# A change to a kernel

A Trainium2 kernel in raw Bass. Each change is traced through the code before it is run; then its result is given, and at the end why.

## The inputs

From the reference program:

~~~python
D_MODEL = 1024
BATCH = 1
SEQ = 512
DEPTH = 2
N_A = DEPTH // 2
N_B = DEPTH - N_A
HEAD_DIM = 64
MEM_LEN = 256
N_MEM_HEADS = 4
MEM_WIDTH = N_MEM_HEADS * HEAD_DIM
MIX_WIDTH = D_MODEL - MEM_WIDTH
CONV_CH = MIX_WIDTH
CONV_WIDTH = 31
N_FOX_HEADS = MIX_WIDTH // HEAD_DIM
D_FF = 2816
FFN_CONV_WIDTH = 3
BLOCK_Q = 128
RMS_EPS = 1e-6
LN_EPS = 1e-5
GRID_W = 64
CHUNK = 128
Q_BLOCK = 128
D_A = D_MODEL // 2
H_A = 8
HD_A = D_A // H_A
D_B = D_MODEL // 2
H_B = D_B // HEAD_DIM
KV_HEADS = 2
Q_PER_KV = H_B // KV_HEADS
D_KV = KV_HEADS * HEAD_DIM
ROPE_AXIS_DIM = HEAD_DIM // 2
ROPE_THETA = 10000.0
EPS = 1e-6
SPLITS = (D_A, D_A, D_A, D_B, D_KV, D_KV, D_B)
D_IN = sum(SPLITS)
D_MIX = D_A + D_B
_drawn_inputs = setup_inputs
def setup_inputs(seed=0):
    out = dict(first_inputs(seed))
    for name, value in second_inputs(seed + 1).items():
        if name != "x":
            out[name + "_2"] = value
    return out
def setup_inputs(seed=0):
    import zlib
    import numpy as np
    out = dict(_drawn_inputs(seed))
    spreads = {}
    factors = {'ln_b': 2.724, 'g_mem': 6.029, 'ln_a_b_2': 3.948, 'q_norm_g_2': 8.0, 'k_norm_g_2': 8.0}
    for name, (base, spread) in spreads.items():
        noise = np.random.default_rng([zlib.crc32(name.encode()), seed]).standard_normal(out[name].shape)
        drawn = base * np.exp(spread * noise) if base else spread * noise
        out[name] = __import__('jax').numpy.asarray(drawn.astype(out[name].dtype))
    for name, factor in factors.items():
        out[name] = (out[name] * factor).astype(out[name].dtype)
    return out
~~~

## The kernel

This version passes the check below. Parts that the changes do not touch are left out, as marked.

~~~python
from contextlib import ExitStack
import concourse.bass as bass
from concourse import mybir
P = 128
T = 512
TM = 256
D = 1024
KT = D // P
HD = 64
MIX = 768
MT = MIX // P
CW = 31
Q = 32
NQ = P // Q
# ... lines 15 to 20 left out
QT = T // P
UNIT = KT * P
SLOTS = 4
LINE = 256
# ... lines 25 to 28 left out
DA = 512
AT = DA // P
CAUSAL = Q * QT * (QT + 1) // 2
# ... lines 32 to 37 left out
DOWN_UNITS = DOWN_PER_TILE * KT
U_MEM0 = 0
U_QM0 = U_MEM0 + 4
U_GLU = U_QM0 + 2
# ... lines 42 to 45 left out
U_B = U_DN0 + DOWN_UNITS
QM_UNIT, Q_UNIT, F_UNIT = 0, 2, 2 + MT
K_UNIT = (9, 10, 12, 14, 16, 18)
V_UNIT = (11, 13, 15, 17, 19, 20)
B_UNITS = F_UNIT + 1 + 2 * MT
# ... lines 51 to 55 left out
ATT_FIRST = 9
# ... lines 57 to 62 left out
UNITS = U_IN2 + 2 * L2_UNITS
# ... lines 64 to 71 left out
    at = 0
# ... lines 73 to 87 left out
        self.sem, self.engine, self.n, self.at = sem, engine, 0, 0
# ... lines 89 to 97 left out
def two_blocks(nc, wstream, xT, memT, params, consts, rope, wsT, sbT, post_rows, out):
# ... lines 99 to 105 left out
    with ctx:
        start = (nc.sbuf_base + 31) // 32 * 32
        cursor = [start]
        def put(name, shape, dt, at=None):
            size = 4 if dt != bf16 else 2
            for n in shape[1:]:
                size *= n
            size = (size + 31) // 32 * 32
            where = cursor[0] if at is None else at
            if at is None:
                cursor[0] += size
            return nc.alloc_sbuf_tensor_at(name, shape, dt, offset=where)
# ... lines 118 to 124 left out
        fs_at = cursor[0]
# ... lines 126 to 130 left out
        prob = [put(f"prob{i}", [P, 2, T], f32, fs_at + i * 2 * T * 4) for i in range(2)]
# ... lines 132 to 146 left out
        nmax = put("nmax", [P, 4], f32)
        rsum = put("rsum", [P, 4], f32)
# ... lines 149 to 158 left out
        h0 = cursor[0] + (xs_at - cursor[0]) % LINE
# ... lines 160 to 172 left out
        ident, ones, mask = cst[:, 0:P], cst[:, P:2 * P], cst[:, 2 * P:3 * P]
# ... lines 174 to 191 left out
        qm0 = take("qm0", [P, 2, T])
        mem_kv0 = take("mem_kv0", [P, 4, TM])
        vm0 = take("vm0", [P, 2, TM])
# ... lines 195 to 200 stand in the diff
        diag = [take(f"diag{i}", [P, max(PE_TAPS), Q]) for i in range(2)]
        chain = [take(f"chain{i}", [P, T]) for i in range(2)]
        take = region()
# ... lines 204 to 216 left out
        prob_m = [put(f"prob_m{i}", [P, NQ, T], f32, at) for i, at in enumerate((pt1_at + 8 * NQ * CAUSAL, fs_at))]
# ... lines 218 to 249 left out
        def probs_of(batch):
            return prob_c[0] if batch % 2 == 0 else prob_c[1] if batch == 1 else prob_c[2]
# ... lines 252 to 257 left out
        banks = ctx.enter_context(nc.psum_tensor("banks", [P, 8, T], f32))
        two_banks = [banks[:, 2 * i:2 * i + 2, :] for i in range(4)]
        bank = [two_banks[i // 2][:, i % 2, :] for i in range(8)]
# ... lines 261 to 287 left out
        def sem(name):
            return ctx.enter_context(nc.semaphore(name))
# ... lines 290 to 304 left out
        acc_free = sem("acc_free")
# ... lines 306 to 317 left out
        dve_did = sem("dve_did")
# ... lines 319 to 333 left out
        vt_down = sem("vt_down")
        at_s = sem("at_s")
        at_max = sem("at_max")
        at_exp = sem("at_exp")
        at_inv = sem("at_inv")
        at_p = sem("at_p")
        at_t = sem("at_t")
        at_pt_even = sem("at_pt_even")
# ... lines 342 to 347 stand in the diff
        swap_in = [sem(f"swap_in{i}") for i in range(2)]
        turned_p = sem("turned_p")
        f_act = sem("f_act")
# ... lines 351 to 371 left out
        o_down = sem("o_down")
# ... lines 373 to 384 left out
        attentions = []
        def attention(name, heads, causal, q_of, k_of, v_of, pt, keys, gates, tile0, read, banks=tight):
# ... lines 387 to 397 left out
        def pt_of(a, p):
            return a.pts[(a.p0 + p) % len(a.pts)]
# ... lines 400 to 403 left out
        def half(h):
            return slice(HD * (h % 2), HD * (h % 2) + HD)
        def mem_attention(name, qm, kv, vm, pt, read, banks=tight):
# ... lines 407 to 413 left out
        att_m0 = mem_attention("m0", qm0, mem_kv0, vm0, [pt0], lambda p: (o_down, p + 1), spaced)
        att_m1 = mem_attention("m1", qm1, mem_kv1, vm1, pt1, lambda p: (o_down, 2 + p + 1), spaced)
# ... lines 416 to 430 left out
        def keys_of(a, qt):
            return (qt + 1) * P if a.causal else a.keys
# ... lines 433 to 445 left out
        def b_block(i):
            return (att_m1, i) if i < att_m1.n else (att_f, i - att_m1.n)
        B_BLOCKS = att_m1.n + att_f.n
        def mem_pair(i):
            return {7: 0, 15: 1}.get(i)
        def fox_pair(i, after):
            p, rest = divmod(i - att_m1.n - QT - after, QT)
            return p if rest == 0 and 0 <= p < MT - 2 else None
        FOX_UNITS = [j for j in range(B_UNITS) if j in K_UNIT or j in V_UNIT]
        def a_steps(j, k):
# ... lines 456 to 463 stand in the diff
            NORMS += [(f"pre{l}", 0, D, EPS_2), (f"ln{l}", AT, DA, EPS_2)]
        norm_at = {}
        count = 0
# ... lines 467 to 482 left out
        VT_M0, VT_M1, VT_F, VT_C0, VT_C1, VT_END = 0, 2, 4, 4 + MT, 5 + MT, 6 + MT
        block = ctx.enter_context(nc.Block())
        @block.sync
        def _(sp):
            def weights(u):
                if u >= SLOTS:
                    sp.wait_ge(unit_lo, u - SLOTS + 1)
                sp.dma_start(raw[u % SLOTS][:], wstream[u]).then_inc(unit_in[u % SLOTS], 16)
            def x_tiles(i):
                sp.dma_start(x[:, 2 * i:2 * i + 2, :], xT[:, 2 * i:2 * i + 2, :]).then_inc(x_in[i], 16)
            weights(0)
            sp.dma_start(par[:, 0:FIRST_PARAMS], params[:, 0:FIRST_PARAMS]).then_inc(gains_in, 16)
            for i in range(4):
                sp.dma_start(memx[:, 2 * i:2 * i + 2, :], memT[:, 2 * i:2 * i + 2, :]).then_inc(mem_in[i], 16)
# ... lines 497 to 504 left out
            sp.dma_start(par[:, FIRST_PARAMS:], params[:, FIRST_PARAMS:]).then_inc(params_in, 16)
            sp.dma_start(cst[:], consts).then_inc(consts_in, 16)
            for u in range(SLOTS + 1, 2 * SLOTS):
                weights(u)
            def weight_groups(first, end):
                with sp.Fori(first, end) as g:
                    for s in range(SLOTS):
                        sp.wait_ge(unit_lo, g * SLOTS + s - SLOTS + 1)
                        sp.dma_start(raw[s][:], wstream[g * SLOTS + s]).then_inc(unit_in[s], 16)
            def exchange_mem(p):
                sp.wait_ge(at_p, 2 * (att_m1.i0 + QT * (p + 1)))
                if p:
                    sp.wait_ge(turned_m, p)
                for c in range(NQ):
                    for a in range(NQ):
                        sp.dma_start(swap_m[Q * c:Q * c + Q, a, :],
                                     prob_m[p][Q * a:Q * a + Q, c, :]).then_inc(swap_m_in, 16)
            def exchange_fox(p, groups):
                sp.wait_ge(at_p, 2 * (att_f.i0 + QT * (p + 1)))
                if p:
                    sp.wait_ge(turned_f, 2 * p)
                else:
                    sp.wait_ge(turned_m, 2)
                for c in groups:
# ... lines 529 to 536 stand in the diff
                    weights(u)
                loaded = max(loaded, ahead)
                exchange_mem(p)
            for p in range(MT):
                ahead = U_B + 12 + 5 * p // 3 + 2 * SLOTS
                for u in range(loaded, ahead):
                    weights(u)
                loaded = max(loaded, ahead)
                exchange_fox(p, range(NQ) if p < MT - 1 else range(NQ // 2))
            while loaded % SLOTS:
                weights(loaded)
                loaded += 1
            groups = (U_IN2 + ATT_FIRST + 2 * SLOTS - 1) // SLOTS
            weight_groups(loaded // SLOTS, groups)
            def exchange(l, batch):
                sp.wait_ge(at_p, 2 * (att_g[l].i0 + 2 * batch + 2))
                if batches(l, batch) > 2:
                    sp.wait_ge(turned_p, 2 * (batches(l, batch) - 2))
                for c in range(QT):
                    for a in range(QT):
                        sp.dma_start(swapped(batch, a // 2)[Q * c:Q * c + Q, a % 2, :, :],
                                     probs_of(batch)[Q * a:Q * a + Q, c, :, :]).then_inc(swap_in[batch % 2], 16)
            loaded = groups * SLOTS
            for l in range(2):
                for batch in range(att_g[l].n // 2):
                    ahead = U_IN2 + l * L2_UNITS + ATT_FIRST + 2 * SLOTS - 1 + (3 * batch + 1) // 2
                    for u in range(loaded, min(ahead, UNITS)):
                        weights(u)
                    loaded = max(loaded, min(ahead, UNITS))
                    exchange(l, batch)
            for u in range(loaded, UNITS):
                weights(u)
            for q in range(QT):
                for c in range(2):
                    sp.wait_ge(x_new, x_parts(1, q, c))
                    sp.dma_start(out[:, q, c], o_sb(2 * q + c)).then_inc(out_done, 16)
            sp.wait_ge(out_done, 16 * KT)
        @block.gpsimd
        def _(pool):
# ... lines 576 to 579 left out
                                        SUB).then_inc(unit_lo, 1)
            def scale_block(a, i):
                nk = keys_of(a, i % QT)
                b = a.i0 + i
# ... lines 584 to 596 stand in the diff
                    scale_block(a, i)
            def lows(first, end):
                n = (end - first) // SLOTS
                if n >= 2:
# ... lines 601 to 606 left out
            def diagonals(t):
# ... lines 608 to 610 left out
                nc.gpsimd.tensor_tensor(diag[t % 2][:, 0:n, :], fold.unsqueeze(1).to_broadcast([P, n, Q]),
                                        par[:, w0:w0 + n].unsqueeze(2).to_broadcast([P, n, Q]),
# ... lines 613 to 648 left out
        def _(act):
# ... lines 650 to 678 left out
            def residual(first, name, no, gain, change):
# ... lines 680 to 688 left out
                A(xs_hi[:, KT - 1, :], x[:, KT - 1, :], ACT.Copy, scale=col(gain, KT - 1)).then_inc(split_hi, 1)
                act.wait_ge(split_lo, KT * (no + 1))
                high_for(first + KT - 1)
            def attend(a, hook):
                pairs = a.heads // 2
                for i in range(a.n + 5):
                    if 2 <= i <= a.n + 1:
                        odd_down(a, i - 2)
                    if i < a.n:
                        exponentials(a, i)
                    if i >= 8 and i % QT == 0 and i // QT - 2 < pairs:
                        hook(i // QT - 2)
            def exponentials(a, i):
                nk = keys_of(a, i % QT)
                b = a.i0 + i
                act.wait_ge(at_max, b + 1)
                if a.stacked:
# ... lines 706 to 708 left out
                    if b >= 2:
                        act.wait_ge(at_inv, b - 1)
                    for e in range(2):
                        n = 2 * (b % 2) + e
                        A(probs_of(i // 2)[:, :, 2 * (i % 2) + e, :],
                          a.s[b % len(a.s)][:, e, :].rearrange("p (c k) -> p c k", k=P), ACT.Exp, bias=nmax[:, n:n + 1],
                          scale=head_r[:, 2 * i + e:2 * i + e + 1], accum_out=rsum[:, n:n + 1]).then_inc(at_exp, 1)
                    return
                if a.causal:
                    p, qt = i // QT, i % QT
                    if qt == 0 and p == 1:
                        act.wait_ge(at_o, 2 * att_m1.p0 + 2)
                    if qt == 0 and p >= 2:
                        act.wait_ge(swap_f_in, 16 * NQ * NQ * (p - 1))
                    act.wait_ge(at_inv, b - 1)
                    for e in range(2):
                        n, at = 2 * (b % 2) + e, causal_at(e, qt)
                        A(prob_f[p % 2][:, :, at:at + nk // NQ].rearrange("p c (t k) -> p t c k", k=Q),
# ... lines 727 to 754 stand in the diff
                    A(xs_hi[:, a.tile0 + p, :], a.o[(a.p0 + p) % len(a.o)][:], ACT.Copy).then_inc(split_hi, 1)
                return hook
            def values_down(no, dst, src_bank):
                act.wait_ge(vt_up, no + 1)
                A(dst, src_bank, ACT.Copy).then_inc(vt_down, 1)
            def ffn(l, up, dn, name):
# ... lines 761 to 763 left out
                with act.Fori(0, FT // 2) as g:
                    for j in range(2):
# ... lines 766 to 770 left out
                        for e, (src, dst) in enumerate(((u_g, t_g), (u_v, t_v))):
                            act.wait_ge(acc_free, g * 4 + (acc0 + 2 * j + e + 1))
# ... lines 773 to 775 left out
                            A(dst[:], src[:, 2:T + 2], ACT.Identity, scale=par[:, bass.ds(ch * 3 + (w0 + 2), 1)],
                              bias=par[:, bass.ds(ch + b0, 1)]).then_inc(tap0, 1)
# ... lines 778 to 780 left out
                        A(hid_hi[:, pair, :], t_g[:], ACT.Copy).then_inc(h_hi, 1)
                for m in range(KT):
                    for c in range(DOWN_PER_TILE):
                        high_for(dn + m * DOWN_PER_TILE + c)
                    act.wait_ge(acc_free, accs_before(dn) + m + 1)
                    if l == 0:
                        square(name, m, x[:, m, :])
                        A(xs_hi[:, m, :], x[:, m, :], ACT.Copy, scale=col("g_mix1", m)).then_inc(split_hi, 1)
                    else:
                        square(name, 2 * m, x[:, m, :])
                        square(name, 2 * m + 1, x[:, m, :], scale=col("g_final", m))
                        A(xs_hi[:, m, :], x[:, m, :], ACT.Copy, scale=g_in[:, m:m + 1]).then_inc(split_hi, 1)
# ... lines 793 to 818 left out
            A(sel[:], gate_of, ACT.Copy).then_inc(consts_b, 1)
            for u in range(7, U_GLU + AHEAD):
                high(u)
            def mem_values_down(t):
                act.wait_ge(vt_up, VT_M0 + 2)
                values_down(VT_M0 + t, vm0[:, :, t * P:(t + 1) * P],
                            bank[5][:, t * TM:t * TM + TM].rearrange("p (k c) -> p k c", c=P))
            def parts_down(t):
                if t:
                    act.wait_ge(fold_up, NQ * t)
                for i in range(NQ):
                    act.wait_ge(part_up, NQ * t + i + 1)
                    A(part[i][:], b_part[i][:], ACT.Copy).then_inc(part_down, 1)
            def gate_sigmoid(t):
                act.wait_ge(acc_free, U_GLU + 2 * t + 2)
                A(gate[t % 2][:], gate[t % 2][:], ACT.Sigmoid, bias=col("b_glu", MT + t)).then_inc(gate_ok, 1)
            for j in range(2 * MT):
                high_for(U_GLU + j)
# ... lines 837 to 839 left out
                if j == 2:
                    exponentials(att_m0, 0)
                if j >= 2 and j % 2 == 0:
                    gate_sigmoid(j // 2 - 1)
                if 7 <= j < 12:
                    parts_down(j - 7)
                for k in range(KT):
# ... lines 847 to 854 stand in the diff
                tile_free(XF_A, U_MEM1 - 1, p)
                act.wait_ge(o_down, p + 1)
                A(xs_hi[:, p, :], qm0[:, p, :], ACT.Copy).then_inc(split_hi, 1)
# ... lines 858 to 860 left out
            A(chan_sum[:], bank[2][:], ACT.Copy).then_inc(ln_rows_down, 1)
# ... lines 862 to 867 left out
            A(rstd_ln[:], bank[4][:], ACT.Copy).then_inc(ln_rows_down, 1)
            high_for(U_OUT0)
            for t in range(MT):
# ... lines 871 to 877 left out
                A(xs_hi[:, 2 + t, :], conv[:, t, :], ACT.Copy).then_inc(split_hi, 1)
            residual(U_OUT0, "f0", SP_F0, "g_ffn0", XF_O0)
            ffn(0, U_UP0, U_DN0, "b")
            def kv_high(k):
                tile_free(XF_Q, U_B + F_UNIT - 1, k)
                A(xs_hi[:, k, :], x[:, k, :], ACT.Copy, scale=col("g_kv", k)).then_inc(split_hi, 1)
            def y_high(k):
                tile_free(XF_KV, U_B + B_UNITS - 1, k)
                act.wait_ge(o_down, 2 + k + 1)
                src = qm1[:, k, :] if k < 2 else qf[:, k - 2, :]
                A(xs_hi[:, k, :], src, ACT.Copy).then_inc(split_hi, 1)
            def y_high_late(p):
                act.wait_ge(at_o, 2 * (att_f.p0 + p) + 2)
                tile_free(XF_KV, U_B + B_UNITS - 1, 2 + p)
                A(xs_hi[:, 2 + p, :], att_f.o[0][:], ACT.Copy).then_inc(split_hi, 1)
# ... lines 893 to 935 left out
            for l in range(2):
# ... lines 937 to 955 left out
                def token_norm():
                    for t in range(AT):
# ... lines 958 to 961 left out
                        A(va[:, t, :], va[:, t, :], ACT.Identity, scale=col(f"lna_g{l}", t),
                          bias=col(f"lna_b{l}", t)).then_inc(s_act, 1)
# ... lines 964 to 983 left out
                def squares_of_o(c, q):
# ... lines 985 to 991 left out
                    A((sq_qk, va_tok)[c][:, q, :], (b_first, b_second)[c][q][:], ACT.Square,
                      accum_out=ss[:, n:n + 1]).then_inc(ss_ok, 1)
# ... lines 994 to 1095 left out
        def _(dve):
# ... lines 1097 to 1177 left out
            def residual(first, name, no, gain):
                for m in range(KT):
# ... lines 1180 to 1188 left out
                    V.tensor_tensor(x[:, m, :], x[:, m, :], src[:], ADD).then_inc(acc_free, 1)
# ... lines 1190 to 1194 left out
            def attend(a, hook):
                pairs = a.heads // 2
                for i in range(a.n + 5):
                    if i < a.n:
                        maxima(a, i)
                    if 1 <= i <= a.n:
                        inverses(a, i - 1)
                    if 2 <= i <= a.n + 1:
                        even_down(a, i - 2)
                    if i >= 8 and i % QT == 0 and i // QT - 2 < pairs:
                        hook(i // QT - 2)
            def maxima(a, i):
                nk = keys_of(a, i % QT)
# ... lines 1208 to 1210 left out
                if b >= 2:
                    dve.wait_ge(at_exp, 2 * (b - 1))
                scores_of = a.s[b % len(a.s)][:, :, 0:nk]
                if a.scale_rows:
                    own.link(V.tensor_reduce(nraw[:], scores_of, AX.X, ALU.max, negate=True))
                    V.tensor_scalar(nmax[:, n:n + 1], nraw[:, 0:1], head_r[:, 2 * i:2 * i + 1], None, MUL)
                    V.tensor_scalar(nmax[:, n + 1:n + 2], nraw[:, 1:2], head_r[:, 2 * i + 1:2 * i + 2], None,
                                    MUL).then_inc(at_max, 1)
                else:
                    if a.causal:
                        diagonal = a.s[b % len(a.s)][:, :, nk - P:nk]
                        own.link(V.tensor_tensor(diagonal, diagonal, mask.unsqueeze(1).to_broadcast([P, 2, P]), ADD))
                    V.tensor_reduce(nmax[:, n:n + 2], scores_of, AX.X, ALU.max, negate=True).then_inc(at_max, 1)
            def inverses(a, i):
                b = a.i0 + i
                n = 2 * (b % 2)
                dve.wait_ge(at_exp, 2 * (b + 1))
# ... lines 1228 to 1241 stand in the diff
                    nth = p if no == SP_YA else k
                    dve.wait_ge(split_hi, KT * no + nth + 1)
                    V.tensor_tensor(xs_lo[:, k, :], a.o[(a.p0 + p) % len(a.o)][:], xs_hi[:, k, :].bitcast(f32),
                                    SUB).then_inc(split_lo, 1)
                return hook
            def ffn(l, up, dn, name):
# ... lines 1248 to 1253 left out
                def pair_down(g, j, banks):
                    pair = g * 2 + j
                    n = g * 2 + (pairs0 + j)
                    for e, dst in enumerate((u_g, u_v)):
                        dve.wait_ge(unit_used, g * 4 + (up + 2 * j + e + 1))
                        V.tensor_tensor(dst[:, 2:T + 2], banks[e], rstd[:], MUL).then_inc(acc_free, 1)
# ... lines 1260 to 1305 left out
            def mem_down(dst, j, first, src):
                dve.wait_ge(unit_used, first + j // 2 * 2 + 2)
                V.tensor_tensor(dst[:, j, :], src[:, j % 2 * TM:j % 2 * TM + TM], rstd_m[:], MUL).then_inc(acc_free, 1)
# ... lines 1309 to 1330 left out
            for j in range(2):
                scaled(qm0[:, j, :], U_QM0 + j, factor=HD ** -0.5, bank=bank[2 + j])
# ... lines 1333 to 1343 left out
            def glu_product(t):
                dve.wait_ge(gate_ok, t + 1)
                V.scalar_tensor_tensor(out=glu[:, t, CW - 1:], in0=glu[:, t, CW - 1:], scalar=col("b_glu", t),
# ... lines 1347 to 1353 stand in the diff
                    if tap < 2:
                        own.did(V.tensor_scalar(c, window, weight, None, MUL))
                    else:
                        dve.wait_ge(dve_did, own.n - 1)
                        own.did(V.scalar_tensor_tensor(out=c, in0=window, scalar=weight, in1=c, op0=MUL, op1=ADD))
                    if tap == DVE_TAPS[t] - 1:
                        own.wait()
# ... lines 1361 to 1367 stand in the diff
                for i in ahead:
                    maxima(att_m0, i)
# ... lines 1370 to 1376 stand in the diff
                for k in range(KT):
                    at = KT * (j % 2) + k
# ... lines 1379 to 1391 stand in the diff
                        inverses(att_m0, 1)
                if 8 <= j < 12:
                    conv_finish(j - 8)
                scaled(glu[:, j // 2, CW - 1:] if j % 2 == 0 else gate[j // 2 % 2][:], U_GLU + j,
# ... lines 1396 to 1402 left out
            layer_norm("ln", (0,), conv, MT, bank[2], Q)
            for p in range(2):
                dve.wait_ge(split_hi, KT * SP_YA + p + 1)
                V.tensor_tensor(xs_lo[:, p, :], qm0[:, p, :], xs_hi[:, p, :].bitcast(f32), SUB).then_inc(split_lo, 1)
# ... lines 1407 to 1722 left out
        def _(pe):
            MM = nc.tensor.matmul
# ... lines 1725 to 1728 left out
            def unit(u, a, hi=xs_hi, lo=xs_lo, width=T, first=None, hook=None, g=0, first_sem=None, lead=0,
                     before=(), freed=None, wait_acc=True,
# ... lines 1731 to 1864 left out
            def values_up(no, src, parts):
                if no >= VT_M1:
                    pe.wait_ge(vt_down, no)
# ... lines 1868 to 1871 left out
            def scores(a, i):
                b = a.i0 + i
                p, qt = i // QT, i % QT
                nk = keys_of(a, qt)
                if a.causal and i < 2:
                    pe.wait_ge(at_exp, 2 * att_f.i0)
                elif b >= len(a.s):
                    pe.wait_ge(at_exp, 2 * (b + 1 - len(a.s)))
                dst = a.s[b % len(a.s)]
                if a.stacked:
                    for e in range(2):
                        q = q_stack[p % 2][e][:, qt * P:(qt + 1) * P]
                        MM(dst[:, e, :], q, k_hi[:, e, :], start=True, stop=False)
                        MM(dst[:, e, :], q, k_lo[:, e, :], start=False, stop=True).then_inc(at_s, 1)
                    return
                for e in range(2):
                    h = 2 * p + e
                    last = MM(dst[:, e, 0:nk], a.q_of(h, qt), a.k_of(h, nk), start=True, stop=not a.causal)
                    if not a.causal:
                        last.then_inc(at_s, 1)
                if a.causal:
# ... lines 1893 to 1935 stand in the diff
                unit(up + 1, a0 + 1, hook={KT - 1: lambda: cast(name)})
                unit(up + 2, a0 + 2, wait_acc=False, dst=bank[4])
                unit(up + 3, a0 + 3, wait_acc=False, dst=bank[5])
# ... lines 1939 to 1942 left out
                with pe.Fori(0, 2) as g:
                    for m in range(4):
                        pe.wait_ge(acc_free, g * 4 + (a0 + m - 1))
# ... lines 1946 to 1971 left out
            def conv_fold(t):
# ... lines 1973 to 1975 left out
                for i in range(NQ):
                    MM(b_fold[Q * i:Q * (i + 1), :], fold, part[i][:], start=True, stop=True).then_inc(fold_up, 1)
# ... lines 1978 to 1987 left out
            def first_unit():
                u, dst = U_MEM0, half_bank(bank[4], 0)
                pe.wait_ge(unit_hi, u + 1)
                for k in range(KT):
                    pe.wait_ge(memsplit_hi, k + 1)
                    MM(dst, w_hi[u % SLOTS][:, k, :], mem_hi[:, k, :], start=k == 0, stop=False)
                    pe.wait_ge(memsplit_lo, k + 1)
                    MM(dst, w_hi[u % SLOTS][:, k, :], mem_lo[:, k, :], start=False, stop=False)
                pe.wait_ge(unit_lo, u + 1)
                for k in range(KT):
                    last = MM(dst, w_lo[u % SLOTS][:, k, :], mem_hi[:, k, :], start=False, stop=k == KT - 1)
                last.then_inc(unit_used, 1)
            def half_bank(b, j):
                return b[:, j % 2 * TM:j % 2 * TM + TM]
            def a_step(i):
                if i < att_m0.n:
# ... lines 2004 to 2016 stand in the diff
                    last = MM(dst[rows, :], ones[:, 0:Q], src(t), start=t < NQ, stop=t + NQ >= MT)
                return last
            def ln_sums(first, end):
                pe.wait_ge(conv_down, end)
                return ln_rows(bank[2], lambda t: conv[:, t, :], range(first, end))
            def ln_total():
                pe.wait_ge(ln_rows_down, 1)
                MM(bank[2][:], ones, chan_sum[:], start=True, stop=True).then_inc(sum_up, 1)
# ... lines 2025 to 2027 left out
            def ln_stat():
                pe.wait_ge(ln_rows_down, 2)
                pe.wait_ge(stat_inv, stat_no["ln"])
                for q in range(QT):
                    last = MM(b_mix[:, q:q + 1], rstd_ln[:, q * P:(q + 1) * P], ones[:, 0:1], start=True, stop=True)
# ... lines 2033 to 2043 left out
            def mem_values_up(t):
                pe.wait_ge(acc_free, U_QM0)
                values_up(VT_M0 + t, mem_kv0[:, 2 + t, :], 2)
# ... lines 2047 to 2050 left out
            for j in range(1, 4):
                mem_unit(U_MEM0 + j, half_bank(bank[4 + j // 2], j))
            unit(U_QM0, U_QM0, first=KT * SP_A, before=[(1, lambda: first_stat("mem", sqm_sum, 2))], wait_acc=False,
                 dst=bank[2])
# ... lines 2055 to 2060 stand in the diff
                    before += [(2 + t, lambda t=t: mem_values_up(t)) for t in range(2)]
                    before.append((5, lambda: cast("x")))
                if j == 2:
                    pe.wait_ge(cast_down, cast_no["x"] + 1)
                unit(U_GLU + j, U_GLU + j, before=before, freed=xs_free if j == 2 * MT - 1 else None, wait_acc=j >= 3,
                     dst=bank[6] if j == 2 else None)
# ... lines 2067 to 2075 stand in the diff
            mem_unit(U_MEM1, half_bank(acc[0], 0))
            conv_parts(MT - 1)
            ln_sums(0, MT - 1)
            conv_fold(MT - 1)
            mem_unit(U_MEM1 + 1, half_bank(acc[0], 1),
                     before=[(3, lambda: ln_sums(MT - 1, MT).then_inc(ln_rows_up, 1)), (6, ln_total)])
            mem_unit(U_MEM1 + 2, half_bank(acc[1], 0))
            mem_unit(U_MEM1 + 3, half_bank(acc[1], 1),
                     before=[(2, lambda: ln_squares(0, NQ)),
# ... lines 2085 to 2089 left out
            pe.wait_ge(acc_free, U_OUT0)
# ... lines 2091 to 2101 left out
            def b_step(i):
                if i < B_BLOCKS:
                    a, n = b_block(i)
                    if a is att_m1 and n == 0:
                        pe.wait_ge(acc_free, accs_before(U_B) + Q_UNIT)
# ... lines 2107 to 2109 left out
                    if a is att_f and n % QT == 0:
                        pe.wait_ge(acc_free, accs_before(U_B) + K_UNIT[n // QT] + 1)
# ... lines 2112 to 2116 left out
            def mem_output(p):
# ... lines 2118 to 2120 left out
                for k in range(2):
                    for e in range(2):
                        pt = prob_m[p][:].rearrange("p a (e q t k) -> p e t q a k", e=2, t=2, k=Q)[:, e, k]
# ... lines 2124 to 2147 left out
            for j in range(B_UNITS):
                before = [(k, lambda i=i: b_step(i)) for k in range(KT) for i in b_steps(j, k)]
                if j - 1 in V_UNIT[:MT - 1]:
                    before.append((3, lambda: fox_values(V_UNIT.index(j - 1))))
                unit(U_B + j, accs_before(U_B) + j,
                     first=KT * SP_Q if j == 0 else KT * SP_KV if j == F_UNIT else None,
                     hook={3: lambda: stat("b")} if j == 0 else {3: lambda: cast("b")} if j == 1 else None,
                     before=before, freed=xs_free if j in (F_UNIT - 1, B_UNITS - 1) else None)
# ... lines 2156 to 2186 left out
            for l in range(2):
# ... lines 2188 to 2203 left out
                HEADS_AT = {
# ... lines 2205 to 2248 left out
                def weigh(batch):
# ... lines 2250 to 2259 left out
                    for k in range(QT):
                        for e in range(2):
                            pt = pt_c[:].rearrange("p a (q e) k -> p e q a k", e=2)[:, e, :, :, k * Q:(k + 1) * Q]
# ... lines 2263 to 2279 left out
                for j in range(3, IN2_UNITS):
                    before = [(k, lambda i=i: attention_step(i)) for k, i in steps_in(j)] + HEADS_AT.get(j, [])
# ... lines 2282 to 2302 left out
                token_output(l, u0 + IN2_UNITS, a0 + IN2_UNITS, KT * (SP_YC0, SP_YC1)[l],
                             before=[(1, lambda: weigh(a.n // 2 - 2)), (4, lambda: weigh(a.n // 2 - 1))])
# ... lines 2305 to 2317 left out
def _stream(a):
# ... lines 2319 to 2337 left out
    for l in range(2):
# ... lines 2339 to 2342 left out
        heads = w[DA:][order]
# ... lines 2344 to 2349 left out
    def put(name, v):
        v = np.asarray(v)
        if v.ndim == 1:
            v = v[:, None]
        n = v.shape[0] // P
        v = v.reshape(n, P, -1).transpose(1, 0, 2).reshape(P, -1)
        cols[:, PARAMS[name]:PARAMS[name] + v.shape[1]] = v
# ... lines 2357 to 2422 left out
~~~

## The check

Each version is built for the chip and then run in the instruction-level simulator with its race detector on. The run must end, and the outputs must be finite and agree with the reference within bounds. A version can fail by a data race, a semaphore race, a deadlock, NaN or inf, wrong values, a read of memory that it has not written, or a refusal by the build. The simulator fills memory that was never written with NaN and refuses most reads of bytes that still belong to an earlier tile.

## Change 1, to the kernel above

~~~diff
--- before.py
+++ after.py
@@ -195,6 +195,8 @@
         pt0_at = take.at()
         pt0 = [take(f"pt0_{i}", [P, 2, T]) for i in range(2)]
         part = [put(f"part{i}", [P, T], f32, pt0_at + i * T * 4) for i in range(NQ)]
+        prob_m0 = [put("prob_m00", [P, NQ, T], f32, fs_at), put("prob_m01", [P, NQ, T], f32, h0)]
+        swap_m0 = [put("swap_m00", [P, NQ, T], f32, pt0_at), put("swap_m01", [P, NQ, T], f32, fs_at)]
         sqm_sum = take("sqm_sum", [P, TM])
         rstd_m = take("rstd_m", [P, TM])
         gate = [take(f"gate{i}", [P, T]) for i in range(2)]
@@ -342,6 +344,8 @@
         at_pt_odd = sem("at_pt_odd")
         at_o = sem("at_o")
         swap_f_in = sem("swap_f_in")
+        swap_m0_in = sem("swap_m0_in")
+        turned_m0 = sem("turned_m0")
         swap_m_in = sem("swap_m_in")
         turned_m = sem("turned_m")
         turned_f = sem("turned_f")
@@ -456,8 +460,9 @@
             return [i for i, at in enumerate(A_AT) if at == (j, k)]
         def b_steps(j, k):
             return [i for i, at in enumerate(B_AT) if at == (j, k)]
-        def pair_ended(s):
-            return (s - 5) // QT if s >= 5 and (s - 5) % QT == 0 else None
+        M0_TURN = {(6, 2): 0, (8, 5): 1}
+        M0_OUT = {(6, 7): 0, (9, 2): 1}
+        M0_DOWN = {(7, 1): 0, (9, 4): 1}
         NORMS = [("mem", KT, D, RMS_EPS), ("x", KT, D, RMS_EPS), ("ln", MT, MIX, LN_EPS), ("f0", KT, D, RMS_EPS),
                  ("b", KT, D, RMS_EPS), ("f1", KT, D, RMS_EPS), ("fin", 2 * KT, D, RMS_EPS)]
         for l in range(2):
@@ -529,8 +534,27 @@
                     for a in range(NQ):
                         sp.dma_start(swap_f[Q * c:Q * c + Q, a, :],
                                      prob_f[p % 2][Q * a:Q * a + Q, c, :]).then_inc(swap_f_in, 16)
-            loaded = (U_B + 7 + 2 * SLOTS - 1) // SLOTS * SLOTS
-            weight_groups(2, loaded // SLOTS)
+            def exchange_mem0(p):
+                sp.wait_ge(at_p, 2 * QT * (p + 1))
+                if p:
+                    sp.wait_ge(at_o, 2 * p)
+                for c in range(NQ):
+                    for a in range(NQ):
+                        sp.dma_start(swap_m0[p][Q * c:Q * c + Q, a, :],
+                                     prob_m0[p][Q * a:Q * a + Q, c, :]).then_inc(swap_m0_in, 16)
+            loaded = 2 * SLOTS
+            for p in range(2):
+                ahead = U_GLU + 4 + 2 * p + 2 * SLOTS
+                for u in range(loaded, ahead):
+                    weights(u)
+                loaded = ahead
+                exchange_mem0(p)
+            while loaded % SLOTS:
+                weights(loaded)
+                loaded += 1
+            groups = (U_B + 7 + 2 * SLOTS - 1) // SLOTS
+            weight_groups(loaded // SLOTS, groups)
+            loaded = groups * SLOTS
             for p in range(2):
                 ahead = U_B + 7 + 4 * p + 2 * SLOTS
                 for u in range(loaded, ahead):
@@ -584,13 +608,14 @@
                 pool.wait_ge(at_inv, b + 1)
                 for e in range(2):
                     n = 2 * (b % 2) + e
-                    p = probs_of(i // 2)[:, :, 2 * (i % 2) + e, :] if a.stacked else prob[b % 2][:, e, 0:nk]
+                    if a.stacked:
+                        p = probs_of(i // 2)[:, :, 2 * (i % 2) + e, :]
                     if a.causal:
                         at = causal_at(e, i % QT)
                         p = prob_f[i // QT % 2][:, :, at:at + nk // NQ]
-                    if a is att_m1:
+                    if a in (att_m0, att_m1):
                         at = mem_at(e, i % QT)
-                        p = prob_m[i // QT][:, :, at:at + nk // NQ]
+                        p = (prob_m0 if a is att_m0 else prob_m)[i // QT][:, :, at:at + nk // NQ]
                     nc.gpsimd.tensor_scalar(p, p, rinv[:, n:n + 1], 1.0, MUL, MUL).then_inc(at_p, 1)
             def scale_probs(a):
                 for i in range(a.n):
@@ -727,28 +752,15 @@
                           a.s[b % len(a.s)][:, e, 0:nk].rearrange("p (t c k) -> p t c k", c=NQ, k=Q), ACT.Exp,
                           bias=nmax[:, n:n + 1], accum_out=rsum[:, n:n + 1]).then_inc(at_exp, 1)
                     return
-                if a is att_m1:
-                    act.wait_ge(at_inv, b - 1)
+                if a in (att_m0, att_m1):
+                    if b >= 2:
+                        act.wait_ge(at_inv, b - 1)
                     for e in range(2):
                         n, at = 2 * (b % 2) + e, mem_at(e, i % QT)
-                        A(prob_m[i // QT][:, :, at:at + nk // NQ].rearrange("p c (t k) -> p t c k", k=Q),
+                        A((prob_m0 if a is att_m0 else prob_m)[i // QT][:, :, at:at + nk // NQ].rearrange("p c (t k) -> p t c k", k=Q),
                           a.s[b % len(a.s)][:, e, 0:nk].rearrange("p (t c k) -> p t c k", c=NQ, k=Q), ACT.Exp,
                           bias=nmax[:, n:n + 1], accum_out=rsum[:, n:n + 1]).then_inc(at_exp, 1)
                     return
-                if b >= 2:
-                    act.wait_ge(at_t, 2 * (b - 1))
-                for e in range(2):
-                    n = 2 * (b % 2) + e
-                    A(prob[b % 2][:, e, 0:nk], a.s[b % len(a.s)][:, e, 0:nk], ACT.Exp, bias=nmax[:, n:n + 1],
-                      accum_out=rsum[:, n:n + 1]).then_inc(at_exp, 1)
-            def odd_down(a, i):
-                p, qt = i // QT, i % QT
-                nt = keys_of(a, qt) // P
-                act.wait_ge(at_t, 2 * (a.i0 + i) + 2)
-                if qt == 0 and a.p0 + p:
-                    act.wait_ge(at_o, 2 * (a.p0 + p + 1 - len(a.pts)))
-                A(pt_of(a, p)[1][:, 0:nt, qt * P:(qt + 1) * P], a.t[1][:, 0:nt * P].rearrange("p (k q) -> p k q", q=P),
-                  ACT.Copy).then_inc(at_pt_odd, 1)
             def out_high(a):
                 def hook(p):
                     act.wait_ge(at_o, 2 * (a.p0 + p) + 2)
@@ -847,8 +859,6 @@
                     for i in a_steps(j, k):
                         if 0 < i < att_m0.n:
                             exponentials(att_m0, i)
-                        if 1 <= i <= att_m0.n:
-                            odd_down(att_m0, i - 1)
             gate_sigmoid(MT - 1)
             high_for(U_MEM1)
             for p in range(2):
@@ -1228,14 +1238,6 @@
                 if b >= 2:
                     dve.wait_ge(at_p, 2 * (b - 1))
                 V.reciprocal(rinv[:, n:n + 2], rsum[:, n:n + 2]).then_inc(at_inv, 1)
-            def even_down(a, i):
-                p, qt = i // QT, i % QT
-                nt = keys_of(a, qt) // P
-                dve.wait_ge(at_t, 2 * (a.i0 + i) + 1)
-                if qt == 0 and a.p0 + p:
-                    dve.wait_ge(at_o, 2 * (a.p0 + p + 1 - len(a.pts)))
-                V.tensor_copy(pt_of(a, p)[0][:, 0:nt, qt * P:(qt + 1) * P],
-                              a.t[0][:, 0:nt * P].rearrange("p (k q) -> p k q", q=P)).then_inc(at_pt_even, 1)
             def out_low(a, no):
                 def hook(p):
                     k = a.tile0 + p
@@ -1347,7 +1349,7 @@
                                        in1=gate[t % 2][:], op0=ADD, op1=MUL).then_inc(glu_ok, 1)
                 dve.wait_ge(glu_ok, t + 1)
             def conv_taps(t, first, end):
-                even = {0: bank[7], 1: bank[7], 3: bank[2], 4: bank[2]}.get(t, chain[0])
+                even = {0: bank[7], 1: bank[7], 4: bank[2]}.get(t, chain[0])
                 for tap in range(first, min(end, DVE_TAPS[t])):
                     c = (even, chain[1])[tap % 2][:]
                     window, weight = glu[:, t, tap:tap + T], col("w_dw_a", t * CW + tap)
@@ -1361,7 +1363,11 @@
                         own.link(V.tensor_tensor(conv[:, t, :], even[:], chain[1][:], ADD))
             def mem_out_down(p):
                 dve.wait_ge(at_o, 2 * p + 2)
-                V.tensor_copy(qm0[:, p, :], att_m0.o[0][:]).then_inc(o_down, 1)
+                V.tensor_copy(qm0[:, p, :], bank[2][:]).then_inc(o_down, 1)
+            def mem_turned(p):
+                dve.wait_ge(swap_m0_in, 16 * NQ * NQ * (p + 1))
+                V.transpose(prob_m0[p][:].rearrange("p a n -> p (a n)"),
+                            swap_m0[p][:].rearrange("p a n -> p (a n)")).then_inc(turned_m0, 1)
             for j in range(2 * MT):
                 t = j // 2 - 1
                 ahead = a_steps(j, 0) + a_steps(j, 1) if j in (2, 4) else []
@@ -1370,7 +1376,6 @@
                     if i == 0:
                         inverses(att_m0, 0)
                         maxima(att_m0, 1)
-                        even_down(att_m0, 0)
                 if j >= 2 and j % 2 == 0:
                     own.wait()
                     glu_product(t)
@@ -1379,13 +1384,12 @@
                     for i in a_steps(j, k):
                         if 1 < i < att_m0.n and i not in ahead:
                             maxima(att_m0, i)
-                        if 1 < i <= att_m0.n:
-                            even_down(att_m0, i - 1)
                         if 1 < i < att_m0.n:
                             inverses(att_m0, i)
-                        p = pair_ended(i)
-                        if p is not None:
-                            mem_out_down(p)
+                    if (j, k) in M0_TURN:
+                        mem_turned(M0_TURN[j, k])
+                    if (j, k) in M0_DOWN:
+                        mem_out_down(M0_DOWN[j, k])
                     if t >= 0:
                         conv_taps(t, at, at + 1)
                     if (j, k) == (2, 2):
@@ -1893,43 +1897,6 @@
                     for e in range(2):
                         MM(dst[:, e, 0:nk], sel[half(e), 2 * p + e:2 * p + e + 1].to_broadcast([HD, P]),
                            a.gates[half(e), 0:nk], start=False, stop=True).then_inc(at_s, 1)
-            def transposes(a, i):
-                b = a.i0 + i
-                for e in range(2):
-                    pe.wait_ge(at_p, 2 * b + e + 1)
-                    if b:
-                        pe.wait_ge(at_pt_odd if e else at_pt_even, b)
-                    for k in range(keys_of(a, i % QT) // P):
-                        last = nc.tensor.transpose(a.t[e][:, k * P:(k + 1) * P],
-                                                   prob[b % 2][:, e, k * P:(k + 1) * P], ident)
-                    last.then_inc(at_t, 1)
-            def output(a, p):
-                n = a.p0 + p
-                pe.wait_ge(at_pt_even, a.i0 + QT * (p + 1))
-                pe.wait_ge(at_pt_odd, a.i0 + QT * (p + 1))
-                n1 = n - len(a.o)
-                if n1 >= 0:
-                    b = [c for c in attentions if c.p0 <= n1][-1]
-                    s, v = b.read(n1 - b.p0)
-                    pe.wait_ge(s, v)
-                nt = a.keys // P
-                for k in range(nt):
-                    q0 = k * P if a.causal else 0
-                    for e in range(2):
-                        last = MM(a.o[n % len(a.o)][half(e), q0:T], a.v_of(2 * p + e, k), pt_of(a, p)[e][:, k, q0:T],
-                                  start=(k == 0), stop=(k == nt - 1))
-                        if k == nt - 1:
-                            last.then_inc(at_o, 1)
-            def attend(a):
-                scores(a, 0)
-                scores(a, 1)
-                for i in range(a.n):
-                    if i + 2 < a.n:
-                        scores(a, i + 2)
-                    transposes(a, i)
-                    if i and i % QT == 0:
-                        output(a, i // QT - 1)
-                output(a, a.heads // 2 - 1)
             def ffn(l, up, dn, name, no):
                 a0 = accs_before(up)
                 unit(up, a0, first=KT * no, hook={KT - 1: lambda: stat(name)})
@@ -2004,13 +1971,18 @@
                     if i == 0:
                         pe.wait_ge(acc_free, U_GLU)
                     scores(att_m0, i)
-                p = pair_ended(i)
-                if p is not None:
-                    output(att_m0, p)
-                if i == 1:
-                    pe.wait_ge(vt_down, VT_M0 + 2)
-                if 1 <= i <= att_m0.n:
-                    transposes(att_m0, i - 1)
+            def a_output(p):
+                pe.wait_ge(turned_m0, p + 1)
+                pe.wait_ge(vt_down, VT_M0 + 2)
+                pe.wait_ge(at_exp, 2 * att_m0.n)
+                if p:
+                    pe.wait_ge(o_down, p)
+                for k in range(2):
+                    for e in range(2):
+                        pt = prob_m0[p][:].rearrange("p a (e q t k) -> p e t q a k", e=2, t=2, k=Q)[:, e, k]
+                        last = MM(bank[2][half(e), :], att_m0.v_of(2 * p + e, k), pt, start=k == 0, stop=k == 1)
+                        if k == 1:
+                            last.then_inc(at_o, 1)
             def ln_rows(dst, src, tiles):
                 for t in tiles:
                     rows = slice(Q * (t % NQ), Q * (t % NQ) + Q)
@@ -2055,6 +2027,7 @@
             unit(U_QM0 + 1, U_QM0 + 1, before=[(5, lambda: cast("mem", 2))], wait_acc=False, dst=bank[3])
             for j in range(2 * MT):
                 before = [(k, lambda i=i: a_step(i)) for k in range(KT) for i in a_steps(j, k)]
+                before += [(k, lambda p=M0_OUT[j, k]: a_output(p)) for k in range(KT) if (j, k) in M0_OUT]
                 if j == 0:
                     before.append((7, lambda: stat("x")))
                 if j == 1:
@@ -2067,9 +2040,8 @@
                 if 7 <= j < 12:
                     conv_fold(j - 7)
                 if j == 6:
-                    pe.wait_ge(at_pt_even, att_m0.n)
-                    pe.wait_ge(at_pt_odd, att_m0.n)
-                    pe.wait_ge(o_down, 2)
+                    pe.wait_ge(acc_free, U_GLU + 3)
+                    pe.wait_ge(vt_down, VT_M0 + 2)
                 if 6 <= j < 11:
                     conv_parts(j - 6)
             pe.wait_ge(acc_free, U_MEM1)
~~~

### Trace

1. Hunks in order.
- Buffers: `prob_m0` [P,4,512] f32 (8192 bytes) at `fs_at` and `h0`; `swap_m0` at `pt0_at` and `fs_at`.
- Semaphores `swap_m0_in`, `turned_m0`.
- `pair_ended` is replaced by tables `M0_TURN`, `M0_OUT`, `M0_DOWN`.
- SP: `exchange_mem0`, with weights unrolled around it.
- Pool: the scale of m0 goes to `prob_m0`. ACT: `Exp` of m0 goes there too, waiting on `at_inv`; `odd_down` is gone.
- DVE: `even_down` is gone, `even` for t=3 becomes `chain[0]`, `mem_out_down` reads bank 2, `mem_turned` is new.
- PE: transposes, `output` and `attend` are gone; `a_output` writes bank 2; the waits after j=6 change.

2. Is the permutation right? Block i=(pair, qt) writes `[query, c, at + (t k)]`, key = 128t+32c+k, 64 columns per (e, qt): 2·4·64 = 512, which fills the row. The DMA puts partitions 32a+r, plane c, at partitions 32c+r, plane a. `V.transpose` works on 32x32 blocks, so partition 32c+k, plane a, column (e,q,t,r) holds key 128t+32c+k for query 128q+32a+r. The `a_output` view gives [key, q, a, r], which is query order, with `[:, e, k]` picking head and key tile. The values match `v_of(2p+e, k)`, and `mem_output` has the same view. Both sides of the transpose start at partition 0, so there are no differing quadrants.

3. Accumulation in bank 2: matmuls go k=0 e=0, k=0 e=1, k=1 e=0, k=1 e=1. `half(e)` is partitions 0-63 or 64-127. A start clears only the quadrants it writes, as the Trainium skill's PSUM page states, so the e=1 start leaves e=0 alone. `at_o` gains 2 per pair, 4 in all, so later thresholds `2 * att_m1.p0 + 2` keep their meaning.

4. Semaphore `swap_m0_in`: 16 DMAs of 16 give 256 per pair. Can the second exchange fill the first count? It waits `at_o >= 2`, which needs `a_output(0)`, which waits `turned_m0 >= 1`, which follows the wait for 256. It cannot. The second wait is 512, the full sum.

5. Bytes at `fs_at`. Exps 0..3 write `prob_m0[0]`, Pool scales them, `at_p >= 8` gates the DMA read, and 256 gates the transpose back into it. PE reads it in `a_output(0)`. The second exchange overwrites it as `swap_m0[1]` after `at_o >= 2`; matmuls complete in order, so both heads are read. The old `prob0`/`prob1` covered the same 8192 bytes from j=2. The new use lasts to (8,5), later than before. Other tenants are in left-out lines, 126 to 130 among them; the visible next user, `prob_m[1]`, belongs to the B layer.

6. Bytes at `pt0_at`: `swap_m0[0]` and `part[0..3]` are the same 8192 bytes. ACT writes `part` at j=7 after `part_up`, from `conv_parts(0)`, issued after unit j=6. In that unit before k=7 PE passed `turned_m0 >= 1`, so DVE had finished reading. Closed by `pe.wait_ge(turned_m0, p + 1)`. Before that, `pt0` lived there already from j=2.

7. Bytes at `h0`: `prob_m0[1]` is written by exps 4..7 and read by PE at (9,2). What sits at the first 8192 bytes of the region is in lines 174 to 191, left out. Nothing printed shows a live tenant between those points; this stays open, with no finding from it.

8. Exponentials: with b>=2, `at_inv >= b-1` means inverse b-2 is done, so `rsum[n]` may be reused. Every block has its own columns, so no write meets an older probability. `rinv` reuse keeps `at_p >= 2(b-1)`. `nmax` reuse keeps `at_exp >= 2(b-1)`. In Pool, `p` is bound for stacked, causal, m0 and m1 alike.

9. SP order and deadlock. Seven gives loaded=8 after the preamble. p=0: ahead = 6+4+8 = 18, weights 8..17; the last waits `unit_lo >= 14`, so unit 13 (j=7) lowered, which with four slots asks PE for about unit 9 (j=3). Then `at_p >= 8`. DVE waits for this at (6,2), PE at (6,7): both later than j=3. p=1: ahead = 20, weights 18, 19, last waits `unit_lo >= 16`, PE about unit 11 (j=5). Then `at_p >= 16` and `at_o >= 2`, met at (6,7). DVE waits at (8,5), PE at (9,2), units 14 and 15, both already loaded. Then loaded=20 is a multiple of 4 and groups start at 5. Correction of the opening figure: loaded=8 comes from `2 * SLOTS`.

10. Does another engine close a cycle? Pool would do so only if something before lowering unit 13 depended on PE beyond (6,7), such as `diagonals(2)`; its order is left out. ACT's `high_for` runs at least two units ahead (`range(7, U_GLU + AHEAD)`), so unit 13 is split by j=5 on ACT. `a_output(0)` waits `at_exp >= 16`. The old PE wait `o_down >= 2` after unit 6 needed step 9 by then, so steps 0..7 all lie at or before it. DVE at (7,1) waits `at_o >= 2`, issued at PE (6,7), which needs only DVE (6,2). No cycle appears.

11. Bank 2. Earlier tenant: unit `U_QM0`, drained before `acc_free >= U_GLU`. If bank 2 is a score bank, `at_exp >= 16` covers it: all maxima and exps have read. `a_output(1)` waits `o_down >= 1`, so DVE's copy of pair 0 is done. DVE then copies at (9,4) and writes bank 2 as `even` for t=4 only at j=10; t=3 (j=8, 9) has been moved off. Without that move DVE's chain would collide, and it is the line `{0: bank[7], 1: bank[7], 4: bank[2]}` that prevents it. `chain[0]` is now used by t=2 and t=3 in succession, on one engine, as `chain[1]` already is and bank 7 for t=0, 1.

12. Removed waits before `conv_parts(0)`: they freed the transpose and output banks, which have no m0 users now. What the two waits there now cover is bank 6 from unit `U_GLU+2`, by `acc_free >= U_GLU + 3`, and bank 5 from the values, by `vt_down >= 2`. Score banks are covered by `at_exp >= 16` inside unit 6.

13. `mem_out_down` writes `qm0[:, p]`, which scores read: all scores ended before `at_exp >= 16`. ACT reads `qm0` after `o_down >= p+1`. `vm0` is read after `vt_down >= 2`.

14. Dropped increments `at_t`, `at_pt_even`, `at_pt_odd`: m1, fox and grid blocks go by exchange, and no printed remaining line waits on them. ACT's and DVE's `attend` still name `odd_down` and `even_down`, harmless unless called, and no call is printed.

15. Weighing: permutation, counts, bank handovers and SP order all close. The riskiest new access is `prob_m0[1]` at `h0`, whose neighbours are hidden; of the visible ones it is `swap_m0[1]` over `prob_m0[0]`, closed by `sp.wait_ge(at_o, 2 * p)`. The forecast is that the version passes.

Verdict before the run: it passes the check (chance of passing: 77 in 100).

### Result

The version passed the check.

## Why change 1 passed

A near version failed with a data race:

~~~text
PsumBankConflict: PSUM bank conflict (core 0): PE WRITE(banks) and the earlier DVE WRITE(banks) both use PSUM bank 2, partitions 0-31, and nothing orders them: the earlier instruction is DVE instruction #152 and engine PE is only synchronized with DVE instructions through #148.
[cut]
~~~

From that version to this one:

~~~diff
--- before.py
+++ after.py
@@ -1350,5 +1350,5 @@
                 dve.wait_ge(glu_ok, t + 1)
             def conv_taps(t, first, end):
-                even = {0: bank[7], 1: bank[7], 3: bank[2], 4: bank[2]}.get(t, chain[0])
+                even = {0: bank[7], 1: bank[7], 4: bank[2]}.get(t, chain[0])
                 for tap in range(first, min(end, DVE_TAPS[t])):
                     c = (even, chain[1])[tap % 2][:]
~~~

Bank 2 was the easiest place to break. `a_output(1)` runs on PE before k=2 of unit j=9 and writes `bank[2][half(e), :]`. Its DVE-side waits are `turned_m0 >= 2`, met at (8,5), and `o_down >= 1`, met at (7,1). The convolution chain has t = j//2 - 1, so t=3 runs at j=8 and 9. Neither of those two waits covers its even taps after (8,5). The new line `even = {0: bank[7], 1: bank[7], 4: bank[2]}.get(t, chain[0])` moves that chain to SBUF.

The near version differs only by `3: bank[2]` in that line. Its message names a PE write after a DVE write in bank 2, partitions 0-31, with PE synchronized only through DVE #148 while the write is #152. The DVE write is a t=3 tap, the only writes that the differing line moves; the PE write is likely `a_output(1)`, and #148 likely `conv_finish(0)`. The message names neither. The rule is in the message and in the skill's PSUM page: two engines need an ordering per bank and quadrant.

The t=4 chain may keep bank 2. It starts at j=10, after DVE's own `mem_out_down(1)` at (9,4), which waits for `at_o >= 4`. In the kernel before the change, PE waited for `o_down >= 2` after unit j=6, so m0's outputs had ended before t=3.

On a chip. No chip run of this version is shown, and a pass in the simulator leaves that open.

The trace in hindsight. The forecast was right. Step 11 decided it: it named the t=3 chain at j=8, 9 and the changed `even` line, which is what the near run confirms. In step 9 "Seven gives loaded=8" is loosely worded but agrees with the code: the preamble's `range(SLOTS + 1, 2 * SLOTS)` ends at unit 7, and `loaded = 2 * SLOTS` is 8. The figures 18, 14, 20 and 16 recount correctly.

Step 10 rested partly on a guess, "at least two units ahead", since `AHEAD` and Pool's order are left out. Steps 5 and 7 left other tenants at `fs_at` and `h0` open. The pass settles those doubts, and the deadlock one, for the simulator only.

To carry over. When a matmul output moves to another PSUM bank and a later unit, list every engine's scratch use of that bank over the new interval, and compare the last instruction covered by the writer's waits with the last scratch access, read or write.
